# A change to a kernel

A Trainium2 kernel in raw Bass. Each change is traced through the code before it is run; then its result is given, and at the end why.

## The inputs

From the reference program:

~~~python
D_MODEL = 1024
BATCH = 1
SEQ = 512
DEPTH = 2
N_HEADS = 8
HEAD_DIM = 64
ATTN_WIDTH = N_HEADS * HEAD_DIM
CONV_CH = 512
CONV_K = 31
D_FF = 2816
D_PLE = 256
Q_BLOCK = 128
EPS = 1e-6
FFN_RES = 0.5
Q0 = 0
K0 = Q0 + ATTN_WIDTH
V0 = K0 + ATTN_WIDTH
F0 = V0 + ATTN_WIDTH
C0 = F0 + N_HEADS
GA0 = C0 + 2 * CONV_CH
GC0 = GA0 + D_MODEL
IN_COLS = GC0 + D_MODEL
DEPTH_2 = 4
N_MIXERS = 4
N_A = (DEPTH_2 + 3) // 4
N_B = (DEPTH_2 + 2) // 4
N_C = (DEPTH_2 + 1) // 4
N_D = DEPTH_2 // 4
NEG_INF = -1e30
SSM_WIDTH = D_MODEL
SSM_GROUP = 16
SSM_GROUPS = SSM_WIDTH // SSM_GROUP
SSM_STATE = 64
DT_MIN = 1e-3
DT_MAX = 1e-1
SWA_HEADS = D_MODEL // HEAD_DIM
SWA_KV_HEADS = SWA_HEADS // 8
SWA_WIDTH = SWA_HEADS * HEAD_DIM
WINDOW = 128
REL_BUCKETS = 32
REL_MAX_DIST = 128
MLA_HEADS = 16
MLA_NOPE = 64
MLA_ROPE = 32
MLA_V = 64
MLA_KV_RANK = 256
MLA_Q_RANK = 768
MLA_WIDTH = MLA_HEADS * MLA_V
ROPE_BASE = 10000.0
SGU_WIDTH = D_MODEL
SGU_CHUNK = 128
SGU_GROUPS = 16
def setup_inputs(seed=0):
    out = dict(first_inputs(seed))
    for name, value in second_inputs(seed + 1).items():
        if name != "x":
            out[name + "_2"] = value
    return out
def setup_inputs(seed=0):
    import zlib
    import numpy as np
    out = dict(_drawn_inputs(seed))
    spreads = {}
    factors = {}
    for name, (base, spread) in spreads.items():
        noise = np.random.default_rng([zlib.crc32(name.encode()), seed]).standard_normal(out[name].shape)
        drawn = base * np.exp(spread * noise) if base else spread * noise
        out[name] = __import__('jax').numpy.asarray(drawn.astype(out[name].dtype))
    for name, factor in factors.items():
        out[name] = (out[name] * factor).astype(out[name].dtype)
    return out
~~~

## The kernel

This version passes the check below. Parts that the changes do not touch are left out, as marked.

~~~python
import collections
from contextlib import ExitStack, contextmanager
import concourse.bass as bass
import numpy as np
from concourse import mybir
F32 = mybir.dt.float32
F32R = mybir.dt.float32r
BF16 = mybir.dt.bfloat16
I32 = mybir.dt.int32
ALU = mybir.AluOpType
ACT = mybir.ActivationFunctionType
AX = mybir.AxisListType
P = 128
# ... lines 14 to 18 left out
SEQ = 512
D = 1024
DC = D // P
TT = SEQ // P
HEADS, HD = 8, 64
# ... lines 24 to 35 left out
MLA_HEADS, NOPE, ROPE, MLA_V = 16, 64, 32, 64
KV_RANK, Q_RANK = 256, 768
QK = NOPE + ROPE
# ... lines 39 to 41 left out
class Signal:
    def __init__(self, handle):
        self.sem = handle
        self.total = 0
# ... lines 46 to 49 left out
class Order:
    def __init__(self, handle):
        self.sem = handle
        self.n = 0
        self.loop = None
        self.last = None
    def value(self):
        return self.n if self.loop is None else self.loop[0] * self.loop[1] + self.n
    def next(self):
        self.n += 1
        self.last = (self.sem, self.value())
        return self.sem, 1
    def gives(self, sem, value):
        self.last = (sem, value)
# ... lines 64 to 66 left out
        self.last = (self.sem, self.value())
# ... lines 68 to 72 left out
        self.last = (self.sem, self.n)
# ... lines 74 to 80 left out
def chunks(ap):
    return ap.rearrange("(c p) n -> p c n", p=P)
class Machine:
    def __init__(self, nc, ctx):
        self.nc, self.ctx = nc, ctx
        sem = lambda n: Signal(ctx.enter_context(nc.semaphore(n)))
# ... lines 87 to 95 left out
        self.root = sem("root")
        self.vec = Order(ctx.enter_context(nc.semaphore("vec_order")))
        self.sca = Order(ctx.enter_context(nc.semaphore("sca_order")))
        self.units = 0
        self.tiles = 0
        self.act_tiles = self.act_out.reserve(2) + 2
        self.unit_k = []
        self.raw_total = [0] * RAW_SLOTS
        self.raw_value = []
        sb = self.sb
        self.X = sb("X", [P, DC, SEQ])
        self.UH = sb("UH", [P, DC, SEQ], F32R)
        self.UL = sb("UL", [P, DC, SEQ], F32R)
        self.RAW = sb("RAW", [P, RAW_SLOTS, UNIT_K, P])
# ... lines 110 to 117 stand in the diff
        self.T = sb("T", [P, SEQ])
        self.T2 = sb("T2", [P, SEQ])
        self.ONES = sb("ONES", [P, P])
        self.IDENT = sb("IDENT", [P, P])
        self.EPSC = sb("EPSC", [P, 1])
        self.ZERO = sb("ZERO", [P, 1])
        self.ps = ctx.enter_context(nc.psum_tensor("ps", [P, 8, SEQ], F32))
    def sb(self, name, shape, dt=F32, ctx=None):
        return (ctx or self.ctx).enter_context(self.nc.sbuf_tensor(name, shape, dt))
class Step:
    def sync(self, e): pass
    def scalar(self, e): pass
    def gpsimd(self, e): pass
    def vector(self, e): pass
    def tensor(self, e): pass
class Tile:
    def __init__(self, units, rhs, vec=None, act=None, cols=P, pre=None, loads=1):
        self.units, self.rhs, self.vec, self.act, self.cols = units, rhs, vec, act, cols
        self.pre, self.loads = pre, loads
class Gemm(Step):
    needs = ()
    def __init__(self, m, iters, tiles, vec_per_iter=0, rhs_ready=0, splits=0, squares=0, root=None):
        self.m, self.iters, self.body, self.vper = m, iters, tiles, vec_per_iter
        self.rhs_ready, self.root = rhs_ready, root
        self.u0, self.t0, self.a0 = m.units, m.tiles, m.act_tiles
        self.nu = sum(len(t.units) for t in tiles)
# ... lines 144 to 158 left out
        self.s0 = m.splits.reserve(iters * splits)
        self.q0 = m.squares.reserve(iters * squares)
# ... lines 161 to 202 left out
    def high(self, e, i, j):
        m = self.m
        last = self.u0 + self.nu * self.iters
# ... lines 206 to 211 left out
        else:
            k = m.unit_k[self.u0 + j]
        g = self.u0 + j
        r, s = g % RAW_SLOTS, g % SPLIT_SLOTS
        rounds = i * (self.nu // RAW_SLOTS)
        e.wait_ge(m.raw_ready[r], m.raw_value[g] + rounds * 16)
        e.wait_ge(m.unit_done.sem, self.unit(i, j))
        e.activation(m.WH[:, s, 0:k, :], m.RAW[:, r, 0:k, :], ACT.Copy).then_inc(m.high_ready.sem, 1)
    def scalar(self, e):
# ... lines 221 to 231 stand in the diff
                    t.act(e, i, m.PRE[:, a % 2, :], m.FUN[:, a % 2, :]).then_inc(m.act_out.sem, 1)
                self.scalar_tail(e, i, n)
    def tensor(self, e):
        m = self.m
        assert self.root is None or self.iters == 1
        for sem, value in self.needs:
            e.wait_ge(sem, value)
        with repeat(e, self.iters) as i:
            for t, n, j, a in self.walk():
# ... lines 241 to 245 left out
                for x, (src, k, k0) in enumerate(t.units):
                    s = (self.u0 + j + x) % SPLIT_SLOTS
                    u = self.unit(i, j + x)
                    e.wait_ge(m.high_ready.sem, u + 1)
                    for c in range(k):
                        if n == 0 or self.iters == 1:
                            e.wait_ge(m.splits.sem, self.rhs_ready + k0 + c + 1)
                        e.matmul(out, m.WH[:, s, c, 0:t.cols], H[:, k0 + c, :], start=(x == 0 and c == 0), stop=False)
# ... lines 254 to 261 stand in the diff
                    for c in range(k):
# ... lines 263 to 268 stand in the diff
        if self.root is not None:
            self.root.vector(e)
        with repeat(e, self.iters) as i:
            if self.iters > 1:
                m.vec.enter(i, self.vper)
                if self.splits_per:
                    m.vec.last = (m.splits.sem, self.s0 + i * self.splits_per)
                elif self.squares_per:
                    m.vec.last = (m.squares.sem, self.q0 + i * self.squares_per)
            self.si = self.qi = 0
            for t, n, j, a in self.walk():
                b = self.bank(n)
                e.wait_ge(m.unit_done.sem, self.unit(i, j + len(t.units)) + 1)
# ... lines 282 to 284 left out
                if t.act is not None:
# ... lines 286 to 288 left out
                    ins = t.pre(e, i, pre, ps) if t.pre else e.tensor_tensor(pre, ps, m.R[0:t.cols, :], ALU.mult)
                    ins.then_inc(m.acc_free[b], 1)
# ... lines 291 to 314 left out
    def frees(self):
        self.m.vec.last = self.freed
        return self.freed[0], 1
    def split(self, e, high, low, src):
        v = self.m.vec
        e.wait_ge(*v.last)
        e.tensor_copy(high, src).then_inc(*v.next())
        e.wait_ge(*v.last)
        self.si += 1
        e.tensor_tensor(low, src, high.bitcast(F32), ALU.subtract).then_inc(*v.gives(self.m.splits.sem, self.s0 + self.i * self.splits_per + self.si))
    def split_gain(self, e, high, low, src, gain):
        v = self.m.vec
        e.wait_ge(*v.last)
        e.tensor_scalar(high, src, gain, None, ALU.mult).then_inc(*v.next())
        e.wait_ge(*v.last)
        self.si += 1
        e.scalar_tensor_tensor(low, src, gain, high.bitcast(F32), ALU.mult, ALU.subtract).then_inc(*v.gives(self.m.splits.sem, self.s0 + self.i * self.splits_per + self.si))
    def square(self, e, src):
        m, v = self.m, self.m.vec
        e.wait_ge(*v.last)
        e.tensor_tensor(m.SQ[:], src, src, ALU.mult).then_inc(*v.next())
        e.wait_ge(*v.last)
        self.qi += 1
        e.tensor_tensor(m.SS[:], m.SS[:], m.SQ[:], ALU.add).then_inc(*v.gives(m.squares.sem, self.q0 + self.i * self.squares_per + self.qi))
    def residual(self, e, i, ps, alpha, gain):
        m = self.m
        x = m.X[:, i, :] if isinstance(i, int) else m.X[:, bass.ds(i, 1), :]
        e.scalar_tensor_tensor(x, ps, alpha, x, ALU.mult, ALU.add).then_inc(*self.frees())
        after_x(self, e, i, gain)
def at(buf, i):
    if isinstance(i, int):
        return buf[:, i, :]
    return buf[:, bass.ds(i, 1), :]
# ... lines 348 to 355 stand in the diff
        self.m, self.n = m, n
        self.dest = m.R if dest is None else dest
        self.need = m.squares.total if need is None else need
        self.b = m.stat.reserve(1)
        self.rb = m.root.reserve(1)
    def tensor(self, e):
        m = self.m
        e.wait_ge(m.squares.sem, self.need)
        e.matmul(m.ps[:, 7, :], m.ONES[:], m.SS[:], start=True, stop=True).then_inc(m.stat.sem, 1)
    def scalar(self, e):
        m = self.m
        e.wait_ge(m.stat.sem, self.b + 1)
        e.activation(m.ROOT[:], m.ps[:, 7, :], ACT.Sqrt, bias=m.EPSC[:, 0:1], scale=1.0 / self.n).then_inc(m.root.sem, 1)
    def vector(self, e):
# ... lines 370 to 372 left out
        e.reciprocal(self.dest[:], m.ROOT[:]).then_inc(*v.next())
# ... lines 374 to 376 left out
class ChunkRoot(Root):
    chunks = DC
    def __init__(self, m, renorm):
        super().__init__(m, D)
        self.renorm = renorm
    def tensor_chunk(self, e, c):
        m = self.m
        e.wait_ge(m.x_squared.sem, self.renorm.r0 + c + 1)
        mm = e.matmul(m.ps[:, 7, :], m.ONES[:], self.renorm.squared(c), start=(c == 0), stop=(c == DC - 1))
        mm.then_inc(m.stat.sem, 1) if c == DC - 1 else mm.then_inc(m.square_used.sem, 1)
class Thread:
    ahead = behind = 0
    def __init__(self, m):
        self.m, self.begun = m, {}
        self.i = self.si = self.qi = 0
        self.splits_per = self.squares_per = 0
    def tensor(self, e): yield
# ... lines 394 to 407 left out
    frees = Gemm.frees
    split = Gemm.split
    square = Gemm.square
class Rest(Step):
    def __init__(self, *threads):
        self.threads = threads
    def tensor(self, e):
        for t in self.threads:
            t.go("tensor", e)
    def vector(self, e):
        for t in self.threads:
            t.go("vector", e)
    def scalar(self, e):
        for t in self.threads:
            t.go("scalar", e)
    def gpsimd(self, e):
        for t in self.threads:
            t.go("gpsimd", e)
    def sync(self, e):
        for t in self.threads:
            t.go("sync", e)
class Begin(Step):
    def __init__(self, thread, **steps):
        self.thread, self.steps = thread, steps
    def vector(self, e):
        self.thread.go("vector", e, self.steps["vector"])
class Woven(Gemm):
    def __init__(self, m, tiles, sides, **kw):
        super().__init__(m, 1, tiles, **kw)
        self.sides, self.done = sides, collections.Counter()
# ... lines 438 to 463 left out
    def __init__(self, m, groups, needs=(), splits=0, squares=0, tiles_out=True):
        self.m, self.groups, self.needs = m, groups, list(needs)
        self.b = m.flips.reserve(len(groups))
        self.s0, self.splits_n = m.splits.reserve(splits), splits
        self.q0, self.squares_n = m.squares.reserve(squares), squares
        self.splits_per = self.squares_per = 0
        self.act0 = m.act_out.total
        self.t0 = m.tiles if tiles_out else 0
    def tensor(self, e):
        m = self.m
        for sem, value in self.needs:
            e.wait_ge(sem, value)
        m.wait_tiles(e, self.t0)
        for g, (pe, _) in enumerate(self.groups):
            if self.b + g - 1 > 0:
                e.wait_ge(m.flip_free.sem, self.b + g - 1)
            pe(e, m.ps[:, 4 + (self.b + g) % 2, :]).then_inc(m.flips.sem, 1)
# ... lines 481 to 483 left out
        for g, (_, vec) in enumerate(self.groups):
# ... lines 485 to 489 left out
    frees = Gemm.frees
    split = Gemm.split
    split_gain = Gemm.split_gain
    square = Gemm.square
class VectorStep(Step):
    def __init__(self, m, body, asks=(), splits=0, squares=0, root=None, needs=()):
        self.m, self.body, self.asks, self.needs = m, body, list(asks), list(needs)
        self.a0 = m.ask.reserve(len(self.asks))
        self.k0 = m.answer.reserve(len(self.asks))
        self.s0, self.splits_n = m.splits.reserve(splits), splits
        self.root = root
        self.q0, self.squares_n = m.squares.reserve(squares), squares
        self.splits_per = self.squares_per = 0
    def tensor(self, e):
        if self.root is not None:
            self.root.tensor(e)
# ... lines 506 to 516 left out
        for sem, value in self.needs:
# ... lines 518 to 526 left out
        self.m.vec.last = (self.m.ask.sem, self.a0 + self.asked)
# ... lines 528 to 531 left out
    split_gain = Gemm.split_gain
    square = Gemm.square
class Renorm(Step):
    def __init__(self, m, gain, next_gain, y):
        self.m, self.gain, self.next_gain, self.y = m, gain, next_gain, y
        n = 0 if next_gain is None else DC
        self.root = Root(m, D)
        self.x0 = m.x_new.reserve(DC)
        self.h0 = m.x_high.reserve(n)
        self.r0 = m.x_squared.reserve(n)
        self.s0 = m.splits.reserve(n)
        self.u0 = m.square_used.reserve(DC - 1 if n else 0)
# ... lines 544 to 546 left out
    def tensor(self, e):
        self.root.tensor(e)
# ... lines 549 to 587 left out
class Attention(Step):
    def __init__(self, m, buf, heads, q, k, v, out, scale, bias=None, mask=None, sink=None,
                 blocks=lambda n: n + 1, needs=(), splits=0):
        self.m, self.buf, self.heads = m, buf, heads
        self.q, self.k, self.v, self.out, self.scale = q, k, v, out, scale
        self.bias, self.mask, self.sink, self.blocks, self.needs = bias, mask, sink, blocks, list(needs)
# ... lines 594 to 598 left out
        self.s0, self.splits_n = m.splits.reserve(splits), splits
# ... lines 600 to 603 left out
        for sem, value in self.needs:
# ... lines 605 to 638 left out
    def vector(self, e):
        m, v, B = self.m, self.m.vec, self.buf
        self.i = self.si = 0
        for x in range(self.n + 4):
            if x < self.n:
                h, n = divmod(x, TT)
                kk = self.blocks(n) * P
# ... lines 646 to 671 left out
            if 1 <= x <= self.n:
                a = x - 1
                kk = self.blocks(a % TT) * P
# ... lines 675 to 687 left out
    def scalar(self, e):
        m, B = self.m, self.buf
        for x in range(self.n + 2):
            if x < self.n:
                h, n = divmod(x, TT)
                kk = self.blocks(n) * P
# ... lines 694 to 700 left out
                e.activation(B.S[:, x % 3, 0:kk], src, ACT.Exp, bias=B.NM[:, c:c + 1], scale=self.scale,
                             accum_out=B.RS[:, c:c + 1]).then_inc(m.exped.sem, 1)
            if x >= 2:
                a = x - 2
                kk = self.blocks(a % TT) * P
# ... lines 706 to 708 left out
                e.activation(B.PT[:, a % 2, 0:kk], m.ps[:, 4 + a % 2, 0:kk], ACT.Copy).then_inc(m.turned.sem, 1)
    split = Gemm.split
    frees = Gemm.frees
class Heads(Thread):
    LAG = 3
    def __init__(self, m, buf, heads, q, k, v, out, add=None, mask=None, blocks=lambda n: n + 1, needs=()):
        super().__init__(m)
        self.buf, self.heads = buf, heads
        self.q, self.k, self.v, self.out, self.add, self.mask = q, k, v, out, add, mask
        self.blocks, self.needs = blocks, list(needs)
        self.n = heads * TT
        self.b = m.scored.reserve(self.n)
# ... lines 721 to 726 stand in the diff
            e.wait_ge(sem, value)
# ... lines 728 to 743 stand in the diff
                e.wait_ge(m.normed.sem, self.b + a + 1)
                if self.b + a > 1:
                    e.wait_ge(m.turned.sem, self.b + a - 1)
                for j in range(self.blocks(n)):
                    mm = e.transpose(m.ps[:, 4 + a % 2, j * P:(j + 1) * P], self.buf.S[:, a % 4, j * P:(j + 1) * P], m.IDENT[:])
                mm.then_inc(m.flipped.sem, 1)
            if x >= lag + 1:
                a = x - lag - 1
                h, n = divmod(a, TT)
# ... lines 753 to 762 left out
    def vector(self, e):
        m, v, B = self.m, self.m.vec, self.buf
        for x in range(self.n + self.LAG + 2):
            if x < self.n:
                kk = self.blocks(x % TT) * P
                c = x % 4
                e.wait_ge(m.scored.sem, self.b + x + 1)
                e.tensor_reduce(B.NM[:, c:c + 1], m.ps[:, 2 + x % 2, 0:kk], AX.X, ALU.max,
                                negate=True).then_inc(*v.gives(m.maxed.sem, self.b + x + 1))
            if 1 <= x <= self.n:
                a = x - 1
                r = a % 4
                kk = self.blocks(a % TT) * P
                e.wait_ge(m.exped.sem, self.b + a + 1)
                e.reciprocal(B.RI[:, r:r + 1], B.RS[:, r:r + 1]).then_inc(*v.next())
                e.wait_ge(*v.last)
                e.tensor_scalar(B.S[:, r, 0:kk], B.S[:, r, 0:kk], B.RI[:, r:r + 1], None,
                                ALU.mult).then_inc(*v.gives(m.normed.sem, self.b + a + 1))
            a = x - self.LAG - 2
            if a >= 0 and a % TT == TT - 1:
                h = a // TT
                e.wait_ge(m.valued.sem, self.b + a + 1)
                p0 = HD * (h % 2)
                self.freed = (m.head_out.sem, self.h0 + h + 1)
# ... lines 787 to 792 stand in the diff
            if x < self.n:
# ... lines 794 to 799 stand in the diff
                             accum_out=B.RS[:, c:c + 1]).then_inc(m.exped.sem, 1)
            if x >= self.LAG:
                a = x - self.LAG
                kk = self.blocks(a % TT) * P
                e.wait_ge(m.flipped.sem, self.b + a + 1)
                if self.b + a > 1:
# ... lines 806 to 811 stand in the diff
    rows, at_ = [], {}
    def put(name, arg, n):
        at_[name] = len(rows)
        rows.extend((arg, r) for r in range(n))
# ... lines 816 to 841 left out
def build(nc, out, a):
    with ExitStack() as ctx:
        m = Machine(nc, ctx)
        sem = lambda n: Signal(ctx.enter_context(nc.semaphore(n)))
        m.flips, m.flip_free = sem("flips"), sem("flip_free")
        m.ask, m.answer = sem("ask"), sem("answer")
        m.scored, m.maxed, m.exped, m.normed = sem("scored"), sem("maxed"), sem("exped"), sem("normed")
# ... lines 849 to 859 left out
        const_in = ctx.enter_context(nc.semaphore("const_in"))
# ... lines 861 to 863 left out
        def wait_tiles(e, t):
            e.wait_ge(m.acc_free[0], (t + 1) // 2 + 1)
            e.wait_ge(m.acc_free[1], t // 2 + 1)
        m.wait_tiles = wait_tiles
        sb = m.sb
        rows, col = vector_rows()
        PV = sb("PV", [P, len(rows)])
        IDENTB = m.IDENTB = sb("IDENTB", [P, P], BF16)
        MASKF = sb("MASKF", [P, P])
        MASKB = sb("MASKB", [P, P], BF16)
# ... lines 874 to 884 left out
        with ExitStack() as ph:
            STAGE = sb("STAGE", [P, 5, P], F32, ph)
            DTROW = sb("DTROW", [ST, 2], F32, ph)
            XIN = sb("XIN", [P, TT, D], F32, ph)
        with ExitStack() as ph:
            G = sb("G", [P, 2 * DC, SEQ], F32, ph)
            Y = sb("Y", [P, CC, SEQ], F32, ph)
            with ExitStack() as sub:
                YP = sb("YP", [P, CC, SEQ], F32, sub)
                QKV = sb("QKV", [P, 3 * CC, SEQ], F32, sub)
                CA = sb("CA", [P, CC, SEQ + CONV_K - 1], F32, sub)
                V = sb("V", [P, TT, ATTN], F32, sub)
                B.S, B.PT = sb("S", [P, 4, SEQ], F32, sub), sb("PT", [P, 2, SEQ], F32, sub)
# ... lines 898 to 900 left out
            with ExitStack() as sub:
                PH, PL = sb("PH", [P, 2, SEQ], F32R, sub), sb("PL", [P, 2, SEQ], F32R, sub)
                PST = sb("PST", [P, TT, PLE], F32, sub)
        with ExitStack() as ph:
            UF, ZG = sb("UF", [P, DC, SEQ], F32, ph), sb("ZG", [P, DC, SEQ], F32, ph)
            with ExitStack() as sub:
                U2 = sb("U2", [P, ST, 2, NC], F32, sub)
                BB, CC_ = sb("BB", [P, 2, ST, GROUP], F32, sub), sb("CC_", [P, 2, ST, GROUP], F32, sub)
# ... lines 909 to 911 left out
                SP_ = sb("SP_", [P, 12, ST], F32, sub)
                KONST = sb("KONST", [P, 4 + GROUP], F32, sub)
                BD = sb("BD", [P, 2, 4, 2 * GROUP], F32, sub)
                PB = sb("PB", [P, 2, 4, TC, GROUP], F32, sub)
                CA_ = sb("CA_", [P, 2, 2, 4, TC + 1, GROUP], F32, sub)
# ... lines 917 to 920 left out
                RT_ = sb("RT_", [P, 2, 4, NC], F32, sub)
# ... lines 922 to 926 left out
        with ExitStack() as ph:
            QB, ZB = sb("QB", [P, DC, SEQ], F32, ph), sb("ZB", [P, DC, SEQ], F32, ph)
            YB = QB
            KB = sb("KB", [P, 3, SEQ], F32, ph)
# ... lines 931 to 933 left out
            HOT = sb("HOT", [33, 3 * P], F32, ph)
            BROW = sb("BROW", [SWA_HEADS, 3 * P], F32, ph)
            SINK = sb("SINK", [P, SWA_HEADS], F32, ph)
            B2 = Buf()
            B2.S, B2.PT = sb("S2", [P, 3, SEQ], F32, ph), sb("PT2", [P, 2, SEQ], F32, ph)
        with ExitStack() as ph:
            ZC = sb("ZC", [P, DC, SEQ], F32, ph)
            YC = sb("YC", [P, DC, SEQ], F32, ph)
            QM = YC
            U2H, U2L = sb("U2H", [P, DC, SEQ], F32R, ph), sb("U2L", [P, DC, SEQ], F32R, ph)
            KM = sb("KM", [P, DC, SEQ], F32, ph)
            VM = sb("VM", [P, TT, SEQ], F32, ph)
# ... lines 946 to 952 stand in the diff
            VF, UG, ZD = [sb(n, [P, DC, SEQ], F32, ph) for n in ("VF", "UG", "ZD")]
            YD = VF
            VTOK = sb("VTOK", [P, TT, D], F32, ph)
            WT, WSG = sb("WT", [P, SGU_GROUPS, P], F32, ph), sb("WSG", [P, SGU_GROUPS, P], F32, ph)
            MS, MU, R2 = [sb(n, [P, SEQ], F32, ph) for n in ("MS", "MU", "R2")]
            TRI = sb("TRI", [P, P], F32, ph)
            SELG = sb("SELG", [SGU_GROUPS, D], F32, ph)
            BSG = sb("BSG", [SGU_GROUPS, P], F32, ph)
        with ExitStack() as ph:
            OUT = sb("OUT", [P, TT, D], F32, ph)
        U = (m.UH, m.UL)
        steps = []
        add = steps.append
        n_stage = [col["_0"], col["_1"] - col["_0"], 2 * ST, CONV_K * CC, CONV_K * CC]
        class Start(Step):
            def tensor(self, e):
                e.sem_inc(m.unit_done.sem, 1)
            def scalar(self, e):
                e.dma_start(m.IDENT[:], a["c_ident"]).then_inc(const_in, 16)
# ... lines 972 to 978 left out
                e.activation(m.WH[:, 0, 0:m.unit_k[0], :], m.RAW[:, 0, 0:m.unit_k[0], :], ACT.Copy).then_inc(m.high_ready.sem, 1)
# ... lines 980 to 1022 left out
        def n_dmas(s):
            lo = sum(n_stage[:s])
# ... lines 1025 to 1027 left out
        def flip_params(s):
            lo, n = sum(n_stage[:s]), n_stage[s]
            def pe(e, bank):
                e.wait_ge(param_in[s], 16 * n_dmas(s))
                if s == 2:
                    e.wait_ge(params_set, 1)
                return e.transpose(bank[:, 0:n], STAGE[0:n, s, :], m.IDENT[0:n, 0:n])
# ... lines 1035 to 1039 left out
        def flip_x(c):
            def pe(e, bank):
                for t in range(TT):
                    if c == 0:
                        e.wait_ge(x_in[t], 16)
                    ins = e.transpose(bank[:, t * P:(t + 1) * P], XIN[:, t, c * P:(c + 1) * P], m.IDENT[:])
                return ins
# ... lines 1047 to 1087 left out
        def mixer(l):
# ... lines 1089 to 1127 left out
                def __init__(self, m):
                    super().__init__(m)
                    self.p0, self.a0 = m.tap_product.reserve(CC * SIDE), m.tap_sum.reserve(CC * (SIDE - 1))
                    self.q0 = m.squares.reserve(CC)
# ... lines 1132 to 1188 left out
                def __init__(self, m):
                    super().__init__(m)
                    self.t0, self.b = m.tiles, m.flips.reserve(TT)
                    self.a0, self.k0 = m.ask.reserve(2), m.answer.reserve(2)
                    self.d0 = m.decayed.reserve(1)
                def tensor(self, e):
                    m.wait_tiles(e, self.t0)
                    for t in range(TT):
                        if self.b + t - 1 > 0:
                            e.wait_ge(m.flip_free.sem, self.b + t - 1)
                        bank = m.ps[:, 4 + (self.b + t) % 2, :]
                        for c in range(CC):
                            ins = e.transpose(bank[:, c * P:(c + 1) * P], QKV[:, 2 * CC + c, t * P:(t + 1) * P], m.IDENT[:])
                        ins.then_inc(m.flips.sem, 1)
                        yield
# ... lines 1204 to 1239 left out
                def turn(self, e, t):
                    e.wait_ge(m.flips.sem, self.b + t + 1)
                    e.tensor_copy(V[:, t, :], m.ps[:, 4 + (self.b + t) % 2, :]).then_inc(*v.gives(m.flip_free.sem, self.b + t + 1))
# ... lines 1243 to 1280 left out
            class ConvOut(Thread):
                def __init__(self, m):
                    super().__init__(m)
                    self.root = Root(m, CONV_CH)
                    self.a0, self.k0 = m.ask.reserve(CC), m.answer.reserve(CC)
                    self.s0 = m.splits.reserve(CC)
                def tensor(self, e):
                    self.root.tensor(e)
                    yield
# ... lines 1290 to 1338 left out
        def ple(l):
# ... lines 1340 to 1342 left out
            def flip_p(c):
                def pe(e, bank):
                    e.wait_ge(ple_in, 16 * (l + 1))
                    for t in range(TT):
                        ins = e.transpose(bank[:, t * P:(t + 1) * P], PST[:, t, c * P:(c + 1) * P], m.IDENT[:])
                    return ins
                def vec(g, e, bank):
                    e.wait_ge(*v.last)
                    e.tensor_copy(m.T[:], bank).then_inc(*g.frees())
# ... lines 1352 to 1360 left out
            add(Gemm(m, 1, [Tile([(lambda i, c=c: wg[:, :, c * P:(c + 1) * P], DC, 0)], U,
                                 act=lambda e, i, pre, fun, c=c: e.activation(G[:, c, :], pre, ACT.Sigmoid))
                            for c in range(DC)], rhs_ready=u_ready, root=Root(m, D)))
            gates = m.act_out.total
            fl.t0 = m.tiles
            add(fl)
            last = l == 1
            def proj(g, e, i, ps, c):
                e.wait_ge(m.act_out.sem, gates)
                e.wait_ge(*v.last)
                e.tensor_tensor(m.T[:], ps, at(G, i * 4 + c), ALU.mult).then_inc(*g.frees())
# ... lines 1372 to 1380 stand in the diff
            add(gp)
            u_ready = gp.s0
        def first_block():
            for l in range(2):
# ... lines 1385 to 1389 left out
        class Load(Step):
            def __init__(self, pairs, extra=(), on_sync=False):
                self.pairs, self.on_sync = pairs, on_sync
                self.need = [(m.squares.sem, m.squares.total), (m.splits.sem, m.splits.total)] + list(extra)
# ... lines 1394 to 1399 left out
            def issue(self, e):
                for sem, value in self.need:
                    e.wait_ge(sem, value)
                for dst, src, sem in self.pairs:
                    e.dma_start(dst, src).then_inc(sem, 16)
        def norm_into_x(gain, next_gain, y=None):
# ... lines 1406 to 1410 left out
        def scaled(dst):
            def vec(g, e, i, ps):
                e.tensor_tensor(dst(i), ps, m.R[:], ALU.mult).then_inc(*g.frees())
            return vec
        def by_four(w, first, n, vec=None, act=None, rhs=U, pre=None, **kw):
# ... lines 1416 to 1422 left out
        def out_gemm(w, y, rhs, ready, needs=(), straight=False):
# ... lines 1424 to 1435 left out
        def s5_load():
            BRAW = [ZG[:, 4 + n, :].rearrange("p (t h) -> p t h", h=GROUP) for n in range(2)]
            CRAW = [ZG[:, 2 * n:2 * n + 2, :].rearrange("p a b -> p (a b)").rearrange("p (c x s) -> p c x s", x=2, s=STATE) for n in range(2)]
            pairs = [(KONST[:], a["c_konst"], s5_in)]
# ... lines 1440 to 1445 left out
        def s5():
# ... lines 1447 to 1451 left out
            S = lambda n: SP_[:, n, :]
# ... lines 1453 to 1458 left out
            def ts(e, o, x, s1, s2, op0, op1):
                ins = e.tensor_scalar(o, x, s1, s2, op0, op1) if s2 is not None else e.tensor_scalar(o, x, s1, None, op0)
# ... lines 1461 to 1480 left out
                def __init__(self, m):
                    super().__init__(m)
                    self.a0, self.k0 = m.ask.reserve(4), m.answer.reserve(4)
                    self.asked = 0
                    self.b = m.flips.reserve(4)
                    self.t0 = m.tiles
# ... lines 1487 to 1613 left out
                def __init__(self, m):
                    super().__init__(m)
                    self.s0 = m.splits.reserve(DC)
# ... lines 1617 to 1885 left out
        def gated_head(z, head0=0):
            def f(g, e, h, ps, p0):
                c = (head0 + h) // 2
                r = slice(p0, p0 + HD)
                e.wait_ge(*v.last)
                e.tensor_tensor(m.T[r, :], ps, z[r, c, :], ALU.mult).then_inc(*v.next())
                e.wait_ge(*v.last)
                e.tensor_copy(m.UH[r, c, :], m.T[r, :]).then_inc(*v.next())
                e.wait_ge(*v.last)
                e.tensor_tensor(m.UL[r, c, :], m.T[r, :], m.UH[r, c, :].bitcast(F32), ALU.subtract).then_inc(*g.frees())
            return f
        def swa():
# ... lines 1898 to 1903 left out
            def pe(e, bank):
                e.wait_ge(swa_in, 64)
                return e.matmul(bank[0:SWA_HEADS, 0:3 * P], RELB[:], HOT[:], start=True, stop=True)
# ... lines 1907 to 1925 left out
            tiles = [Tile([(lambda i, k=k: [w[:, :, KV0 + k * HD:KV0 + (k + 1) * HD]] * 2, DC, 0)], U, vec=scaled(lambda i, k=k: KB[:, k, :]), loads=2)
# ... lines 1927 to 1934 left out
            def pe2(e, bank):
                for t in range(TT):
                    ins = e.transpose(bank[:, t * P:(t + 1) * P], KB[:, 2, t * P:(t + 1) * P], m.IDENT[:])
# ... lines 1938 to 1949 left out
            att = Attention(m, B2, SWA_HEADS, q=lambda h, n: QB[rows_(h), h // 2, n * P:(n + 1) * P],
# ... lines 1951 to 1956 left out
        def mla():
            w = chunks(a["c_w_in_2"][0])
            wq, wkv = chunks(a["c_w_uq_2"][0]), chunks(a["c_w_ukv_2"][0])
            ROPE0 = Q_RANK + KV_RANK
            Z0 = ROPE0 + ROPE
            H2 = ROPE // 2
            top, swp = slice(NOPE, NOPE + ROPE), slice(NOPE + ROPE, NOPE + 2 * ROPE)
            add(Load([(RT[top, :], a["c_cos"], mla_in), (RT[swp, :], a["c_sin"], mla_in)]))
            def latent(c, gain):
                def f(g, e, i, ps):
                    e.wait_ge(*v.last)
                    e.tensor_tensor(m.T[:], ps, m.R[:], ALU.mult).then_inc(*g.frees())
# ... lines 1969 to 1974 left out
            gq = Gemm(m, 1, tiles_of(0, 6, "c_q_norm"), rhs_ready=u_ready, splits=6, squares=6, root=m.chunk_root)
# ... lines 1976 to 1978 left out
            def rope_k(g, e, i, ps):
                e.wait_ge(*v.last)
                e.wait_ge(mla_in, 32)
                e.tensor_tensor(m.T[top, :], ps[0:ROPE, :], RT[top, :], ALU.mult).then_inc(*v.next())
                e.wait_ge(*v.last)
                e.tensor_tensor(m.T2[top, :], ps[ROPE:2 * ROPE, :], RT[swp, :], ALU.mult).then_inc(*g.frees())
                e.wait_ge(*v.last)
                e.tensor_tensor(m.T[top, :], m.T[top, :], m.T2[top, :], ALU.add).then_inc(*v.next())
                e.wait_ge(*v.last)
                e.tensor_tensor(m.T[top, :], m.T[top, :], m.R[top, :], ALU.mult).then_inc(*v.next())
                e.wait_ge(*v.last)
                for h in range(8):
                    e.tensor_copy(KM[top, h, :], m.T[top, :]).then_inc(*v.next())
            add(Gemm(m, 1, [Tile([(lambda i: [w[:, :, ROPE0:Z0], w[:, :, ROPE0 + H2:Z0], w[:, :, ROPE0:ROPE0 + H2]], DC, 0)], U,
                                 cols=2 * ROPE, vec=rope_k, loads=3)], rhs_ready=u_ready, root=Root(m, KV_RANK, dest=RK)))
            add(by_four(w, Z0, DC, act=lambda c: (lambda e, i, pre, fun: e.activation(at(ZC, i * 4 + c), pre, ACT.Silu)),
                        rhs_ready=u_ready))
            class Tables(Step):
                def vector(self, e):
# ... lines 1998 to 2003 stand in the diff
            tb.gates = m.act_out.total
            add(tb)
# ... lines 2006 to 2045 stand in the diff
            add(Load([(WSG[:], a["d_w_s_2"][0].rearrange("g t s -> t g s"), sgu_in), (TRI[:], a["c_tri"], sgu_in),
                      (SELG[:], a["c_selg"], sgu_in), (BSG[:], a["d_b_s_2"][0], sgu_in)]))
            def v_tile(c):
                def f(g, e, i, ps):
                    x = at(VF, i * 4 + c)
                    e.wait_ge(*v.last)
                    e.tensor_tensor(MS[:], MS[:], x, ALU.add).then_inc(*v.next())
                    g.square(e, x)
                return f
            class Clear(Step):
# ... lines 2056 to 2064 left out
                def tensor(self, e):
                    e.wait_ge(m.squares.sem, self.need)
                    e.matmul(m.ps[:, 6, :], m.ONES[:], MS[:], start=True, stop=True)
                    e.matmul(m.ps[:, 7, :], m.ONES[:], m.SS[:], start=True, stop=True).then_inc(m.stat.sem, 1)
                def vector(self, e):
                    pass
            def layer_norm(s, e):
# ... lines 2072 to 2075 left out
                e.tensor_tensor(m.T[:], MU[:], MU[:], ALU.mult).then_inc(*v.next())
# ... lines 2077 to 2102 left out
            def flip_w(g0):
                def pe(e, bank):
                    e.wait_ge(sgu_in, 64)
                    for g in range(4):
                        ins = e.transpose(bank[:, g * P:(g + 1) * P], WSG[:, g0 + g, :], m.IDENT[:])
                    return ins
                return pe, lambda s, e, bank: e.tensor_tensor(
                    WT[:, g0:g0 + 4, :], bank.rearrange("p (g t) -> p g t", t=P), TRI[:].unsqueeze(1).to_broadcast([P, 4, P]), ALU.mult).then_inc(*s.frees())
            def flip_v(t, c0):
                def pe(e, bank):
                    for c in range(4):
                        ins = e.transpose(bank[:, c * P:(c + 1) * P], VF[:, c0 + c, t * P:(t + 1) * P], m.IDENT[:])
                    return ins
                return pe, lambda s, e, bank: e.tensor_copy(VTOK[:, t, c0 * P:(c0 + 4) * P], bank).then_inc(*s.frees())
            mix_in = Flips(m, [flip_w(g0) for g0 in range(0, SGU_GROUPS, 4)] + [flip_v(t, c0) for t in range(TT) for c0 in (0, 4)])
            add(mix_in)
            def mix(c):
                def pe(e, bank):
                    e.matmul(bank, SELG[:, c * P:(c + 1) * P], BSG[:].unsqueeze(1).to_broadcast([SGU_GROUPS, TT, P]), start=True, stop=False,
                             skip_group_check=True)
                    for g in range(2):
                        for t in range(TT):
                            ins = e.matmul(bank[HD * g:HD * g + HD, t * P:(t + 1) * P], VTOK[:, t, (2 * c + g) * HD:(2 * c + g + 1) * HD],
                                           WT[:, 2 * c + g, :], start=False, stop=(g == 1 and t == TT - 1), skip_group_check=True)
                    return ins
# ... lines 2128 to 2163 left out
            def pe(e, bank):
                e.wait_ge(m.x_new.sem, x0 + c0 + 4)
                for c in range(4):
                    ins = e.transpose(bank[:, c * P:(c + 1) * P], m.X[:, c0 + c, t * P:(t + 1) * P], m.IDENT[:])
                return ins
# ... lines 2169 to 2244 left out
~~~

## The check

Each version is built for the chip and then run in the instruction-level simulator with its race detector on. The run must end, and the outputs must be finite and agree with the reference within bounds. A version can fail by a data race, a semaphore race, a deadlock, NaN or inf, wrong values, a read of memory that it has not written, or a refusal by the build. The simulator fills memory that was never written with NaN and refuses most reads of bytes that still belong to an earlier tile. The race detector takes semaphore waits and drains, with what follows from them, as order. Queue order serves between TensorE's matmuls and transposes, except in the row-tile case below; on another engine it does not order a compute instruction's write after an earlier compute instruction's read, whatever the distance. It also counts as data races, when nothing orders them, two engines on one PSUM bank and 32-partition quadrant, reads included; two matmuls from different row tiles of one tiling mode into one bank and quadrant; and two Pool instructions in which different Q7 cores both read or both write the same 16 partitions, the cores being counted from each operand's start partition. A wait on an engine's compute instruction covers its earlier compute instructions. Most reads of SBUF or PSUM bytes last written under another tensor's name are refused, padding included.

## Change 1, to the kernel above

~~~diff
--- before.py
+++ after.py
@@ -110,8 +110,8 @@
         self.WH = sb("WH", [P, SPLIT_SLOTS, UNIT_K, P], F32R)
         self.WL = sb("WL", [P, SPLIT_SLOTS, UNIT_K, P], F32R)
         self.R = sb("R", [P, SEQ])
-        self.ROOT = sb("ROOT", [P, SEQ])
-        self.SQ = sb("SQ", [P, SEQ])
+        self.TURN = sb("TURN", [P, 2, SEQ])
+        self.ROOT, self.SQ = self.TURN[:, 0, :], self.TURN[:, 1, :]
         self.SS = sb("SS", [P, SEQ])
         self.PRE = sb("PRE", [P, 2, SEQ])
         self.FUN = sb("FUN", [P, 2, SEQ])
@@ -221,11 +221,14 @@
         m = self.m
         with repeat(e, self.iters) as i:
             for t, n, j, a in self.walk():
+                ahead = 1 if self.root is not None and len(t.units) == 1 else 0
                 for x in range(len(t.units)):
-                    if self.iters > 1 or self.u0 + j + x + 1 < len(m.unit_k):
+                    if (n == 0 or not ahead) and (self.iters > 1 or self.u0 + j + x + 1 < len(m.unit_k)):
                         self.high(e, i, j + x + 1)
                 if self.root is not None and n == 0:
                     self.root.scalar(e)
+                if ahead and j + 2 <= self.nu and self.u0 + j + 2 < len(m.unit_k):
+                    self.high(e, i, j + 2)
                 if t.act is not None:
                     a = self.a0 + a
                     e.wait_ge(m.acc_free[self.bank(n)], self.free(i, n) + 1)
@@ -254,8 +257,6 @@
                         e.matmul(out, m.WH[:, s, c, 0:t.cols], L[:, k0 + c, :], start=False, stop=False)
                         if root is not None and root.chunks:
                             root.tensor_chunk(e, k0 + c)
-                    if root is not None and x == len(t.units) - 1 and not root.chunks:
-                        root.tensor(e)
                     if x == len(t.units) - 1:
                         self.tensor_mid(e, i, n)
                     e.wait_ge(m.low_ready.sem, u + 1 + RAW_SLOTS)
@@ -263,6 +264,8 @@
                         last = x == len(t.units) - 1 and c == k - 1
                         mm = e.matmul(out, m.WL[:, s, c, 0:t.cols], H[:, k0 + c, :], start=False, stop=last)
                     mm.then_inc(m.unit_done.sem, 1)
+                if root is not None and not root.chunks:
+                    root.tensor(e)
                 self.tensor_tail(e, i, n)
     def vector(self, e):
         m = self.m
@@ -348,8 +351,8 @@
 def after_x(g, e, i, gain):
     m = g.m
     x = at(m.X, i)
+    g.split_gain(e, at(m.UH, i), at(m.UL, i), x, gain)
     g.square(e, x)
-    g.split_gain(e, at(m.UH, i), at(m.UL, i), x, gain)
 class Root(Step):
     chunks = 0
     def __init__(self, m, n, need=None, dest=None):
@@ -721,6 +724,17 @@
         assert self.b % 2 == 0
         self.h0 = m.head_out.reserve(heads)
         self.t0 = m.tiles
+    def score(self, e, h, n, x):
+        m = self.m
+        if self.b + x > 1:
+            e.wait_ge(m.exped.sem, self.b + x - 1)
+        kk = self.blocks(n) * P
+        out = m.ps[:, 2 + x % 2, 0:kk]
+        e.matmul(out, self.q(h, n), self.k(h, n), start=True, stop=False)
+        if self.add is not None:
+            w, row = self.add(h, n)
+            e.matmul(out, w, row, start=False, stop=False)
+        return e.matmul(m.ps[:, 2 + x % 2, kk - P:kk], m.IDENTB[:], self.mask, start=False, stop=True)
     def tensor(self, e):
         m, lag = self.m, self.LAG
         for sem, value in self.needs:
@@ -728,16 +742,7 @@
         m.wait_tiles(e, self.t0)
         for x in range(self.n + lag + 1):
             if x < self.n:
-                h, n = divmod(x, TT)
-                if self.b + x > 1:
-                    e.wait_ge(m.exped.sem, self.b + x - 1)
-                kk = self.blocks(n) * P
-                out = m.ps[:, 2 + x % 2, 0:kk]
-                e.matmul(out, self.q(h, n), self.k(h, n), start=True, stop=False)
-                if self.add is not None:
-                    w, row = self.add(h, n)
-                    e.matmul(out, w, row, start=False, stop=False)
-                e.matmul(m.ps[:, 2 + x % 2, kk - P:kk], m.IDENTB[:], self.mask, start=False, stop=True).then_inc(m.scored.sem, 1)
+                self.score(e, *divmod(x, TT), x).then_inc(m.scored.sem, 1)
             if lag <= x < self.n + lag:
                 a = x - lag
                 h, n = divmod(a, TT)
@@ -787,6 +792,8 @@
                 self.out(self, e, h, m.ps[p0:p0 + HD, 6 + h % 2, :], p0)
             yield
         e.wait_ge(*v.last)
+    def values(self, e, h, n, x):
+        pass
     def scalar(self, e):
         m, B = self.m, self.buf
         for x in range(self.n + self.LAG):
@@ -794,6 +801,7 @@
                 kk = self.blocks(x % TT) * P
                 c = x % 4
                 e.wait_ge(m.maxed.sem, self.b + x + 1)
+                self.values(e, *divmod(x, TT), x)
                 if x > 3:
                     e.wait_ge(m.flipped.sem, self.b + x - 3)
                 e.activation(B.S[:, c, 0:kk], m.ps[:, 2 + x % 2, 0:kk], ACT.Exp, bias=B.NM[:, c:c + 1],
@@ -806,6 +814,32 @@
                     e.wait_ge(m.valued.sem, self.b + a - 1)
                 e.activation(B.PT[:, a % 2, 0:kk], m.ps[:, 4 + a % 2, 0:kk], ACT.Copy).then_inc(m.turned.sem, 1)
             yield
+class LatentHeads(Heads):
+    def __init__(self, m, *args, turn, to, ready, **kw):
+        super().__init__(m, *args, **kw)
+        self.turn, self.to, self.ready = turn, to, ready
+    def blocks_of(self, h, n, x):
+        if h % 2:
+            return 0, 0, None
+        if n == 0:
+            return 0, TT - 1, self.m.ps[:, 2 + x % 2, P:TT * P]
+        if n == 1:
+            return TT - 1, TT, self.m.ps[:, 2 + x % 2, 2 * P:3 * P]
+        return 0, 0, None
+    def score(self, e, h, n, x):
+        m = self.m
+        if n == 0:
+            m.wait_tiles(e, self.ready(h))
+        lo, hi, bank = self.blocks_of(h, n, x)
+        if self.b + x > 1:
+            e.wait_ge(m.exped.sem, self.b + x - 1)
+        for t in range(lo, hi):
+            e.transpose(bank[:, (t - lo) * P:(t - lo + 1) * P], self.turn(h, t), m.IDENT[:])
+        return super().score(e, h, n, x)
+    def values(self, e, h, n, x):
+        lo, hi, bank = self.blocks_of(h, n, x)
+        if hi > lo:
+            e.activation(self.to(h, slice(lo, hi)), bank.rearrange("p (t x) -> p t x", x=P), ACT.Copy)
 class Buf:
     pass
 def vector_rows():
@@ -946,7 +980,7 @@
             RT = sb("RT", [P, SEQ], F32, ph)
             RQ, RK = sb("RQ", [P, SEQ], F32, ph), sb("RK", [P, SEQ], F32, ph)
             B3 = Buf()
-            B3.S, B3.PT = sb("S3", [P, 3, SEQ], F32, ph), m.FUN
+            B3.S, B3.PT = sb("S3", [P, 4, SEQ], F32, ph), m.TURN
         for x in (B2, B3):
             x.MX, x.NM, x.RS, x.RI, x.ES = B.MX, B.NM, B.RS, B.RI, B.ES
         with ExitStack() as ph:
@@ -1372,9 +1406,9 @@
                 e.wait_ge(*v.last)
                 x = at(m.X, i * 4 + c)
                 e.tensor_tensor(x, x, m.T[:], ALU.add).then_inc(*v.next())
-                g.square(e, x)
                 if not last:
                     g.split_gain(e, at(m.UH, i * 4 + c), at(m.UL, i * 4 + c), x, gcol("g_ff1", i * 4 + (c + DC)))
+                g.square(e, x)
             gp = Gemm(m, 2, [Tile([(lambda i, c=c: wp[:, :, bass.ds(i * 4 * P + c * P, P)], 2, 0)], (PH, PL),
                                   vec=lambda g, e, i, ps, c=c: proj(g, e, i, ps, c)) for c in range(4)],
                       vec_per_iter=8 if last else 12, rhs_ready=fl.s0, splits=0 if last else 4, squares=4)
@@ -1998,6 +2032,8 @@
                     e.wait_ge(m.act_out.sem, self.gates)
                     e.wait_ge(*v.last)
                     both = slice(NOPE, NOPE + 2 * ROPE)
+                    e.tensor_scalar(RQ[:], RQ[:], QK ** -0.5, None, ALU.mult).then_inc(*v.next())
+                    e.wait_ge(*v.last)
                     e.tensor_tensor(RT[both, :], RT[both, :], RQ[both, :], ALU.mult).then_inc(*v.next())
                     e.wait_ge(*v.last)
             tb = Tables()
@@ -2006,40 +2042,40 @@
             def query(h):
                 def f(g, e, i, ps):
                     e.wait_ge(*v.last)
-                    e.tensor_tensor(QM[0:NOPE, h, :], ps[0:NOPE, :], RQ[0:NOPE, :], ALU.mult).then_inc(*v.next())
+                    e.tensor_tensor(QM[0:NOPE, h % 8, :], ps[0:NOPE, :], RQ[0:NOPE, :], ALU.mult).then_inc(*v.next())
                     e.tensor_tensor(m.T[top, :], ps[top, :], RT[top, :], ALU.mult).then_inc(*v.next())
                     e.tensor_tensor(m.T2[top, :], ps[swp, :], RT[swp, :], ALU.mult).then_inc(*g.frees())
                     e.wait_ge(*v.last)
-                    e.tensor_tensor(QM[top, h, :], m.T[top, :], m.T2[top, :], ALU.add).then_inc(*v.next())
+                    e.tensor_tensor(QM[top, h % 8, :], m.T[top, :], m.T2[top, :], ALU.add).then_inc(*v.next())
                 return f
             VT = lambda k: (m.PRE if k < 2 else m.FUN)[:, k % 2, :]
             def key_value(h):
                 def f(g, e, i, ps):
                     r = slice(HD * (h % 2), HD * (h % 2) + HD)
                     e.wait_ge(*v.last)
-                    e.tensor_tensor(KM[0:NOPE, h, :], ps[0:NOPE, :], RK[0:NOPE, :], ALU.mult).then_inc(*v.next())
-                    e.tensor_tensor(VT(h // 2)[r, :], ps[NOPE:2 * NOPE, :], RK[NOPE:2 * NOPE, :], ALU.mult).then_inc(*g.frees())
+                    e.tensor_tensor(KM[0:NOPE, h % 8, :], ps[0:NOPE, :], RK[0:NOPE, :], ALU.mult).then_inc(*v.next())
+                    e.tensor_tensor(VT(h // 2 % 4)[r, :], ps[NOPE:2 * NOPE, :], RK[NOPE:2 * NOPE, :], ALU.mult).then_inc(*g.frees())
                 return f
-            for half in range(2):
-                tiles = []
-                for h in range(8):
-                    q0 = (half * 8 + h) * QK
-                    r0 = q0 + NOPE
-                    kv0 = (half * 8 + h) * (NOPE + MLA_V)
-                    tiles.append(Tile([(lambda i, kv0=kv0: wkv[:, :, kv0:kv0 + P], 2, 6)], (U2H, U2L), vec=key_value(h)))
-                    tiles.append(Tile([(lambda i, q0=q0, r0=r0: [wq[:, :, q0:q0 + QK], wq[:, :, r0 + H2:r0 + ROPE], wq[:, :, r0:r0 + H2]], 6, 0)],
-                                      (U2H, U2L), vec=query(h), loads=3))
-                add(Gemm(m, 1, tiles, rhs_ready=gq.s0))
-                def flip_v(t):
-                    def pe(e, bank):
-                        for k in range(4):
-                            ins = e.transpose(bank[:, k * P:(k + 1) * P], VT(k)[:, t * P:(t + 1) * P], m.IDENT[:])
-                        return ins
-                    return pe, lambda g, e, bank: e.tensor_copy(VM[:, t, :], bank).then_inc(*g.frees())
-                add(Flips(m, [flip_v(t) for t in range(TT)]))
-                add(Attention(m, B3, 8, q=lambda h, n: QM[0:QK, h, n * P:(n + 1) * P], k=lambda h, n: KM[0:QK, h, 0:(n + 1) * P],
-                              v=lambda h, n, j: VM[:, j, h * HD:(h + 1) * HD], out=gated_head(ZC, 8 * half), scale=QK ** -0.5,
-                              mask=MASKB[:], needs=[(m.flip_free.sem, m.flips.total)]))
+            def key_tile(h):
+                kv0 = h * (NOPE + MLA_V)
+                return Tile([(lambda i: wkv[:, :, kv0:kv0 + P], 2, 6)], (U2H, U2L), vec=key_value(h))
+            def query_tile(h):
+                q0 = h * QK
+                r0 = q0 + NOPE
+                return Tile([(lambda i: [wq[:, :, q0:q0 + QK], wq[:, :, r0 + H2:r0 + ROPE], wq[:, :, r0:r0 + H2]], 6, 0)],
+                            (U2H, U2L), vec=query(h), loads=3)
+            pair = lambda p: [query_tile(2 * p), query_tile(2 * p + 1), key_tile(2 * p), key_tile(2 * p + 1)]
+            pairs = MLA_HEADS // 2
+            tiles0 = m.tiles
+            add(Gemm(m, 1, pair(0), rhs_ready=gq.s0))
+            att = LatentHeads(m, B3, MLA_HEADS, q=lambda h, n: QM[0:QK, h % 8, n * P:(n + 1) * P], k=lambda h, n: KM[0:QK, h % 8, 0:(n + 1) * P],
+                              v=lambda h, n, j: VM[:, j, h % 8 * HD:(h % 8 + 1) * HD], out=gated_head(ZC), mask=MASKB[:],
+                              turn=lambda h, t: VT(h // 2 % 4)[:, t * P:(t + 1) * P], to=lambda h, ts: VM[:, ts, h % 8 * HD:(h % 8 + 2) * HD],
+                              ready=lambda h: tiles0 + 4 * (h // 2 + 1))
+            pace = 8 * (pairs - 1)
+            add(Woven(m, [t for p in range(1, pairs) for t in pair(p)],
+                      [(att, {"tensor": pace, "vector": pace, "scalar": pace})], rhs_ready=gq.s0))
+            add(Rest(att))
             out_gemm(chunks(a["c_w_out_2"][0]), YC, U, m.splits.total - DC, needs=[(m.head_out.sem, m.head_out.total)])
         def sgu():
             w = chunks(a["d_w_in_2"][0])
~~~

### Trace

1. Hunks in order.
 - `TURN` [P,2,SEQ] replaces `ROOT` and `SQ`, which become slices of it; bytes are unchanged.
 - `Gemm.scalar`: under a root with single-unit tiles, `high` runs two units ahead.
 - `Gemm.tensor`: a plain `root.tensor` moves to after the tile's last `unit_done`.
 - `after_x` and `proj`: `split_gain` precedes `square`.
 - `Heads`: `score` is factored out; an empty `values` hook is added.
 - `LatentHeads`: transposes into free columns of banks 2/3; ScalarE copies them to `VM`.
 - `B3.S` goes to 4 slots (+2 KiB); `B3.PT` is `m.TURN`.
 - `Tables` scales `RQ`.
 - MLA: `h % 8` slots, one `Gemm`, one `Woven`, `Rest`; `Flips` and `Attention` go.

2. `high` indices. For a root gemm of nu=8: n=0 gives `high(1)`, then the root, then `high(2)`. n=1 gives `high(3)`; n=6 gives `high(8)`. n=7 has j+2=9>8 and emits none. Units 1..8 appear once each. For nu=1 only `high(1)` runs. No unit is lost or doubled.

3. Does the lookahead make a cycle? `high(2)` waits `unit_done` at u0+2. `Start` adds one, so this means unit 0 is finished. ScalarE waits `stat` first; TensorE emits it after unit 0, needing `high(0)` and `squares`, and not `high(2)`. Later, `high(n+2)` waits unit n, which needs the accumulator freed by tile n-2, whose `PRE` slot needs act n-4. Everything points backwards.

4. Moved root. It now comes after `tensor_mid` at n=0. Could a side step there wait on a vector still in `root.vector`? The new `Woven` passes no root, so not here. Other `Woven` calls and the body of `tensor_mid` are left out. A `Heads` side would need three steps at n=0: x=2 is the first waiting on `exped` of this run. Nothing printed shows that.

5. `split_gain` before `square` in loops. At entry of a later iteration `m.vec.last = (m.splits.sem, ...)`, yet the final instructions are now the two of `square`. Does something overtake them? The first `proj` waits that splits value, then writes `T`; the pending square touches X[3], `SQ` and `SS`, not `T`. The next wait is on `g.frees()`, issued after the square on VectorE, so it covers it. `X` of the new index comes after that. In `residual` the unguarded write hits a different X chunk, and the next wait again covers. For the following `Root`, TensorE waits `squares`, and `root.vector` follows from that. `next()` calls per tile remain three, so `vec_per_iter=12` holds.

6. `TURN` as PT. ScalarE writes slot a%2 at x=a+3, after waiting `maxed`, a VectorE increment later than all `SQ` use and the `reciprocal` reading `ROOT`. One tensor name covers both uses. A later `square` on VectorE follows its waits on `valued`, so the value matmuls have finished reading PT.

7. Score bank layout. At n=0, kk=128: scores in columns 0:128, transposes of blocks 0..2 in 128:512. At n=1, kk=256: block 3 in 256:384. The columns are disjoint. `start=True` afterwards clears the bank's bits; the Trainium skill's PSUM page says only bits are cleared and unwritten bytes keep their data, readable. The mask matmul accumulates only on kk-128:kk, just written by the score. No stale accumulation follows.

8. Bank exclusivity. `score` waits `exped` b+x-1 ahead of the transposes, so exp x-2 and the copy before it have ended. `values` follows `e.wait_ge(m.maxed.sem, self.b + x + 1)`, so VectorE has left that bank and TensorE's group has finished. The copy has no increment, but exp x follows it on ScalarE and increments `exped`; a wait there covers it.

9. `VM` before reading. Head h even writes 128 columns, both heads of the pair: `VT` rows 0:64 and 64:128 become columns h%8·64 onwards. [P,3,P] and [P,1,P] match source and destination. PT for a is copied at ScalarE step a+3, after the copies at a, and block 3 (step x+1) is needed only at n=3. The value matmul's own wait line is left out, but `turned` is what tracks PT. Overwrite at h=8, x=32: ScalarE has already waited `valued` b+27, past heads 0 and 1 (a≤7).

10. `ready`. For h=2, x=8: `tiles0 + 8`, all of pair 1. Each pair ends in two key tiles; their `frees` sits on the `VT` write, and the trailing unfreed `QM[top]` add of a query precedes them on VectorE. Waiting on both acc counters covers it. This is why queries come first.

11. Pace: 56 steps over 28 tiles, apparently two a tile (the scheduler is left out). x=8 then falls at woven tile 4, while tiles 0..3 hold pair 1. TensorE waits on tiles already computed. VectorE step x needs `scored` x, `exped` x-1 and `valued` x-5; ScalarE needs `maxed` x, `flipped` x-3 and `valued` x-5; TensorE needs `exped` x-2, `normed` x-3, `turned` x-4 and, at a head's first value matmul, the `head_out` of two heads before. Next weights are copied ahead of the scalar tail. No cycle closes.

12. Slot reuse. Pair p+4 overwrites `VT`, `QM` and `KM` slots of pair p at tiles 4(p+3) on; scores of p ended by tile 4p+3, and VectorE waits a later `unit_done`. The first `VT` in `PRE` follows `Tables`' wait on all `act_out`.

13. Scale. `RQ` is scaled after `wait_ge(*v.last)`, then a wait precedes RT·RQ. Both nope and rope query parts carry QK^-0.5 once; `KM` uses `RK`. `Heads` has no scale argument. The masked value stays huge.

14. `gated_head(ZC)` takes h 0..15 to chunks 0..7 on matching partitions; `out_gemm` waits the `head_out` total. Banks 6/7 meet no root in `Woven`. Counter b follows SWA's `Attention`, whose reservations are left out.

15. Weighing: the riskiest access is the transposed block sharing a score bank. It is closed by the `exped` wait before the transposes and the `maxed` wait before the copy. The loop-entry `vec.last` is closed by `frees`. The residual doubt is the left-out `Woven` schedule together with the moved root. A pass is forecast.

Verdict before the run: it passes the check (chance of passing: 72 in 100).

### Result

The version failed with a semaphore race.

~~~text
SemaphoreRace: Activation (I-4301) waits for semaphore $102 raw_ready2 >= 2144, which can be met by SP (I-1493) (incremented it to 2144) and also by SP (I-1495) (incremented it to 2176): on hardware the wait may pass after either.
~~~

## Trying a fix

ScalarE waits for 2144 on `raw_ready2`. SP I-1493 brings it to 2144 and SP I-1495 to 2176, 32 more. Two further DMAs of 16 account for that, so 2144 is the first of three loads of one unit. In `high`, the wait is `m.raw_value[g] + rounds * 16`, where g is `self.u0 + j` of the first iteration: past the first iteration of a looped gemm this holds only for units of one load. At the end of the last iteration of an iterated gemm, the unit copied ahead is the next gemm's first. Before `pair(0)` that is the `by_four` of `ZC`, likely two iterations. The change puts `query_tile`, `loads=3`, first where a key tile with one load stood, so the count falls 32 short. A one-load unit must come first. A key tile should still end each pair, so that `ready` by itself covers the `QM[top]` adds. Key, query, query, key gives both.

~~~diff
--- before.py
+++ after.py
@@ -2065,5 +2065,5 @@
                 return Tile([(lambda i: [wq[:, :, q0:q0 + QK], wq[:, :, r0 + H2:r0 + ROPE], wq[:, :, r0:r0 + H2]], 6, 0)],
                             (U2H, U2L), vec=query(h), loads=3)
-            pair = lambda p: [query_tile(2 * p), query_tile(2 * p + 1), key_tile(2 * p), key_tile(2 * p + 1)]
+            pair = lambda p: [key_tile(2 * p), query_tile(2 * p), query_tile(2 * p + 1), key_tile(2 * p + 1)]
             pairs = MLA_HEADS // 2
             tiles0 = m.tiles
~~~

The unit after the iterated gemm again has one load, so the wait counts all its data. The last key tile's `frees` still follows both `QM[top]` adds on VectorE, so `ready` holds. Slots return four pairs later, as before, and each first VectorE access waits `v.last`. Space is unchanged. The left-out weaving and the transposes in the score banks may still hide a second fault, so a pass is likely but not sure. Chance of passing: 72 in 100.

The patched version passed the check.

The run confirms that a one-load unit ahead of the queries clears the race; the patched version was not run on a chip. The patch cures the fault and gives up nothing printed. "A one-load unit must come first" is too strong: the count in `high` could be mended instead, and it stays wrong for any later gemm that follows a looped one and begins with a unit of more than one load. The two iterations of `by_four` were a guess, and the lines that fill `m.raw_value` and the first branch of `high` are left out, so the account of the 32 rests on the printed formula, the message and this run. The new order of pairs 1 to 7 was not tested alone.

## Why change 1 failed

The rule is in `high`: 16 per round holds across the last trip of a looped gemm only if the next gemm's first unit is one DMA. Before the change, each half appended its `key_value(h)` tile, of one load, ahead of the query. A chip would be harmed too: the Trainium skill's DMA page says that only the full count means that the data has landed, so `ACT.Copy` could read `RAW` too early.

The trace in hindsight. Step 2 is true as far as it goes, but it stops short. It counted which units `high` is called for ("Units 1..8 appear once each") and never evaluated the value that each call waits for. It also looked only at root gemms, not at a looped gemm's last trip. Step 10 then met the new order and approved it: "This is why queries come first". It did not ask which gemm copies the first query ahead. Step 15 weighed only the shared bank, the loop entry, the `Woven` schedule and the moved root, and its forecast of a pass was false.

The evidence was printed: `rounds * 16` in `high`, `loads=3` on `query_tile`, `loads=1` as the default, and the removed lines that appended the key tile before the query tile. Evaluating j = nu at i = 1 against a three-load unit gives a shortage of 32, if `RAW_SLOTS` is 4. Its line is left out, but four tiles a trip and a slot named `raw_ready2` fit that value.

Step 10's reason asks only for a key tile at the end of a pair, not for queries at its start. The patched version keeps that end. Inside the `Woven`, a pair that begins with a query is safe from this fault, since `iters` is 1 and `rounds` is 0.

To carry over. When a change reorders tiles with different `loads`, evaluate the wait value of the prefetch that crosses from a looped gemm into the next one, not only its unit index. A per-round constant of 16 holds only if that first unit is one DMA.
